# A change to a kernel

A Trainium2 kernel in raw Bass. Each change is traced through the code before it is run; then its result is given, and at the end why.

## The inputs

From the reference program:

~~~python
D_MODEL = 2048
BATCH = 1
SEQ = 256
DEPTH = 1
CHUNK = 64
PLE_DIM = 256
ATT_HEAD_DIM = 64
ATT_HEADS = D_MODEL // ATT_HEAD_DIM
ATT_KV_HEADS = ATT_HEADS // 8
WINDOW = 128
WIN_CHUNKS = WINDOW // CHUNK
ROPE_THETA = 10000.0
ATT_WIDTH = ATT_HEADS * ATT_HEAD_DIM
ATT_KV_WIDTH = ATT_KV_HEADS * ATT_HEAD_DIM
DN_KEY_DIM = 128
DN_VAL_DIM = 128
DN_HEADS = D_MODEL // DN_VAL_DIM
DN_QK_WIDTH = DN_HEADS * DN_KEY_DIM
DN_V_WIDTH = DN_HEADS * DN_VAL_DIM
DN_CONV_CH = 2 * DN_QK_WIDTH + DN_V_WIDTH
CONV_WIDTH = 4
D_FF = ((8 * D_MODEL + 3 * 256 - 1) // (3 * 256)) * 256
IN_SPLITS = (ATT_WIDTH, ATT_KV_WIDTH, ATT_KV_WIDTH, DN_QK_WIDTH, DN_QK_WIDTH, DN_V_WIDTH,
             DN_V_WIDTH, DN_HEADS, DN_HEADS, D_MODEL, D_MODEL)
IN_IS_VALUE = (False, False, True, False, False, True, False, False, False, False, False)
IN_WIDTH = sum(IN_SPLITS)
LN_EPS = 1e-5
RMS_EPS = 1e-6
L2_EPS = 1e-6
DEEPNORM_ALPHA = (2.0 * DEPTH) ** 0.25
~~~

The reference program's inputs, by name, type and shape:

~~~text
x: float32 [1, 256, 2048]
p: float32 [1, 1, 256, 256]
w_in: float32 [1, 2048, 14880]
b_in: float32 [1, 14880]
att_sinks: float32 [1, 32]
dn_conv_w: float32 [1, 4, 6144]
dn_a_log: float32 [1, 16]
dn_dt_bias: float32 [1, 16]
dn_norm_g: float32 [1, 128]
w_br_att: float32 [1, 2048, 2048]
w_br_dn: float32 [1, 2048, 2048]
w_out: float32 [1, 2048, 2048]
ln_mix_g: float32 [1, 2048]
ln_mix_b: float32 [1, 2048]
w_ffn_gate: float32 [1, 2048, 5632]
w_ffn_up: float32 [1, 2048, 5632]
w_ffn_down: float32 [1, 5632, 2048]
w_ple_gate: float32 [1, 2048, 2048]
b_ple_gate: float32 [1, 2048]
w_ple_proj: float32 [1, 256, 2048]
ln_ffn_g: float32 [1, 2048]
ln_ffn_b: float32 [1, 2048]
~~~

## The kernel

This version passes the check below. Parts that the changes do not touch are left out, as marked.

~~~python
from contextlib import ExitStack
import numpy as np
import concourse.bass as bass
from concourse import mybir
F32 = mybir.dt.float32
F32R = mybir.dt.float32r
ALU = mybir.AluOpType
ACT = mybir.ActivationFunctionType
AX = mybir.AxisListType
ds = bass.ds
P = 128
T = 256
TT = T // P
D = 2048
KT = D // P
CH = 64
NCH = T // CH
HEADS = 16
PAIRS = HEADS // 2
ATT_HEADS, HD, KV = 32, 64, 4
# ... lines 21 to 30 left out
AQ, AK, AV = 0, 2048, 2304
DQ, DK, DV, DZ = 2560, 4608, 6656, 8704
DB, GA, GB = 10752, 10784, 12832
# ... lines 34 to 45 left out
LEAD = 6
LEVELS = (1, 2, 4, 8, 16, 32)
C_IDENT, C_CUM, C_CAUSAL, C_ONES = 0, 128, 256, 384
C_NEGM = 512
C_NEGMT = C_NEGM + 128 * len(LEVELS)
C_COS = C_NEGMT + 128 * len(LEVELS)
C_SIN = C_COS + TT * 32
C_PREV = C_SIN + TT * 32
C_KEEP = C_PREV + PAIRS
C_SAME, C_SEL0, C_SEL1 = C_KEEP, C_KEEP + 128, C_KEEP + 256
# ... lines 56 to 64 stand in the diff
    return ONCE_OF[name][1] if name in ONCE_OF else v
SERIES = {"tanh": (0, 4), "a_level": (1, 5), "inverse": (0, 5), "inverse_t": (0, 6),
          "y_prod": (1, 5), "y_out": (1, 5), "x_prod": (1, 4), "xt_prod": (1, 5), "v_prod": (0, 4), "v_out": (0, 4),
          "o_prod": (0, 4), "rhs": (1, 3), "state": (0, 3), "ks_prod": (1, 3)}
def nth(name, n, p):
    first, count = SERIES[name]
    return count * p + n - first + 1
def constants():
# ... lines 73 to 76 left out
    c[:, C_IDENT:C_IDENT + P] = i == j
    c[:, C_CUM:C_CUM + P] = same & (i <= j)
    c[:, C_CAUSAL:C_CAUSAL + P] = np.where(same & (j <= i), 0.0, BIG)
# ... lines 80 to 95 left out
class Pos:
    def __init__(self, q, per=0, i=0):
        self.q, self.dyn = q, per * i
    def val(self, n, k=1):
        return (self.q + n) * k + self.dyn * k
    def slot(self, n):
        return (self.q + n) % RING
    def raw(self, n):
        u = (self.q + n) // 4
        return u % RAW, 16 * (u // RAW + 1) + self.dyn
def build(nc, A, out):
    ctx = ExitStack()
    with ctx:
        at = [nc.sbuf_base + (-nc.sbuf_base) % 32]
        def place(name, shape, dtype=F32, where=None):
            size = 4
            for n in shape[1:]:
                size *= n
            size += -size % 32
            top = at if where is None else where
            if size >= 1024:
                top[0] += -top[0] % 512
            off = top[0]
            top[0] += size
            assert off + size <= nc.sbuf_usable_end, (name, off, size)
            return nc.alloc_sbuf_tensor_at(name, shape, dtype, offset=off)
# ... lines 122 to 126 left out
        xh = place("xh", [P, KT, T], F32R)
        xl = place("xl", [P, KT, T], F32R)
# ... lines 129 to 131 left out
        qb_at = at[0]
        qbuf = place("qbuf", [P, PAIRS, 512])
# ... lines 134 to 136 left out
        cst = place("cst", [P, C_KEEP])
        bcol = place("bcol", [P, 97])
        cw = place("cw", [P, 4, 48])
        graw = place("graw", [P, TT, HEADS])
        gcol = place("gcol", [P, TT, HEADS])
        beta = place("beta", [P, TT, HEADS])
        bhalf = place("bhalf", [P, TT, HEADS])
        nbeg = place("nbeg", [P, TT, HEADS])
# ... lines 145 to 152 left out
        vall = place("vall", [P, PAIRS, 2, HD])
# ... lines 154 to 171 left out
        QK = place("QK", [P, 4, P])
        QKT = place("QKT", [P, 4, P])
        bv = place("bv", [P, 4, P])
        kd = place("kd", [P, 4, P])
        S = place("S", [P, 2, P])
# ... lines 177 to 179 left out
        pTE = place("pTE", [P, 512], where=o)
        pTO = place("pTO", [P, 512], where=o)
# ... lines 182 to 186 left out
        vS = place("vS", [P, 2, HD])
        sm = place("sm", [P, 8, 8])
        o = [odn_at]
        xrow = place("xrow", [P, TT, D], where=o)
        o = [ws_at]
        rowsA = place("rowsA", [P, 3, P], where=o)
        biasq = place("biasq", [P, 2560], where=o)
        krow = place("krow", [P, TT, 512], where=o)
# ... lines 195 to 208 stand in the diff
        gt = place("gt", [P, 2, 2, T], where=o)
        yt = place("yt", [P, 2, 2, T], where=o)
        o = [qb_at]
        merged = place("merged", [P, KT, T], where=o)
        o = [qb_at]
        res = place("res", [P, TT, D], where=o)
        hid_at = o[0]
        hh = place("hh", [P, FT, T], F32R, where=o)
        hl = place("hl", [P, FT, T], F32R, where=o)
        ff = place("ff", [P, 2, 2, T], where=o)
        o = [ws_at]
        lng = place("lng", [P, D], where=o)
        lnb = place("lnb", [P, D], where=o)
        pb = place("pb", [P, D], where=o)
        pg = place("pg", [P, 2, TT, 512], where=o)
        lns = place("lns", [P, TT, 32], where=o)
# ... lines 225 to 227 left out
        dense = ctx.enter_context(nc.psum_tensor("dense", [P, 4, 512], F32))
        C = ctx.enter_context(nc.psum_tensor("chain", [P, 4, 512], F32))
        sems = {}
        def sem(name):
            name = ONCE_OF[name][0] if name in ONCE_OF else name
            if name not in sems:
                sems[name] = ctx.enter_context(nc.semaphore(name))
            return sems[name]
# ... lines 236 to 250 left out
        def att_cols(b):
            return qbuf[:, 2 * (b // 2):2 * (b // 2) + 2, :].rearrange("p t (u c) -> p u t c", u=4)[
                :, 2 * (b % 2):2 * (b % 2) + 2]
        lnst_of = {1: lns, 2: lnst}
        w_in = A["w_in"][0]
# ... lines 256 to 258 left out
        @block.sync
        def _(sp):
            def load(pos, u, src, shape=(8, 256)):
                n = 4 * u
                slot, val = pos.raw(n)
                if (pos.q + n) // 4 >= RAW:
                    sp.wait_ge(sem("lo_ready"), pos.val(n - 4 * RAW + 4))
                dst = raw[:, slot, :shape[0] * shape[1]].rearrange("p (k n) -> p k n", k=shape[0])
# ... lines 267 to 277 stand in the diff
                        load(Pos(16 + 16 * e, 32, m), j,
                             rows_unit(w_in, 4 * j, ds(1024 * m + 512 * e, 512)), (4, 512))
            sp.wait_ge(sem("rows_out"), 1)
            v4 = vall[:].rearrange("p (g t) n d -> p g t n d", g=KV)
            kr = krow[:, :, 256:512].rearrange("p t (g d) -> p t g d", g=KV)
            sp.dma_start(v4[0:64, :, 1, 0, :], kr[64:128, 0, :, :]).then_inc(sem("v_moved"), 16)
            sp.dma_start(v4[64:128, :, 0, 0, :], kr[0:64, 0, :, :]).then_inc(sem("v_moved"), 16)
            sp.dma_start(v4[64:128, :, 1, 0, :], kr[0:64, 1, :, :]).then_inc(sem("v_moved"), 16)
            with sp.Fori(0, PAIRS) as i:
                for s, off in enumerate((DQ, DK, DV, DZ)):
                    for h in range(2):
                        load(Pos(4 * U_LOOP, 32, i), 2 * s + h, unit_cols(w_in, h, ds(off + 256 * i, 256)))
            for off, w, base in ((GA, A["w_br_att"][0], U_YA), (GB, A["w_br_dn"][0], U_YD)):
                with sp.Fori(0, 8) as j:
                    for h in range(2):
                        load(Pos(4 * base, 16, j), h, unit_cols(w_in, h, ds(32 * (8 * j + off // 32), 256)))
# ... lines 294 to 307 left out
            with sp.Fori(0, FF // 256) as f:
                for g, w in enumerate((A["w_ffn_gate"][0], A["w_ffn_up"][0])):
                    for h in range(2):
                        load(Pos(4 * U_FFN, 16, f), 2 * g + h, unit_cols(w, h, ds(256 * f, 256)))
            for c in range(4):
                for j in range(FT // 4):
                    load(Pos(4 * U_DOWN), (FT // 4) * c + j,
                         rows_unit(A["w_ffn_down"][0], 4 * j, slice(512 * c, 512 * c + 512)), (4, 512))
            for n in range(2 * TT):
                t, c = n // 2, slice(1024 * (n % 2), 1024 * (n % 2) + 1024)
                sp.wait_ge(sem("out_rows"), n + 1)
                sp.dma_start(out[0][t * P:(t + 1) * P, c], res[:, t, c]).then_inc(sem("stored"), 16)
            sp.wait_ge(sem("stored"), 16 * 2 * TT)
        @block.gpsimd
        def _(pool):
            pool.memset(kTall[:].rearrange("p (g t) n -> p g t n", t=TT)[:, :, 0, 0:64], 0.0).then_inc(sem("k_zero"), 1)
# ... lines 324 to 331 stand in the diff
            pool.dma_start(rowsA[0:64, 0, :], rows(b_in[DQ:DB])).then_inc(sem("rows_in"), 16)
            pool.dma_start(rowsA[64:96, 0, :], rows(b_in[GA:GB + D])).then_inc(sem("rows_in"), 16)
            pool.dma_start(rowsA[96:97, 0, :], A["dn_norm_g"][0:1]).then_inc(sem("rows_in"), 16)
            taps = A["dn_conv_w"][0].rearrange("j (t p) -> (j t) p", p=P)
            pool.dma_start(rowsA[:, 1, :], taps[0:128]).then_inc(sem("rows_in"), 16)
            pool.dma_start(rowsA[0:64, 2, :], taps[128:192]).then_inc(sem("rows_in"), 16)
            pool.dma_start(cst2[:], A["consts"][:, C_KEEP:C_END]).then_inc(sem("cst2_in"), 16)
            pool.dma_start(prow[:], A["p"][0, 0].rearrange("(t p) n -> p t n", p=P)).then_inc(sem("p_in"), 16)
            pool.dma_start(sinkraw[:], A["att_sinks"][0].partition_broadcast(P)).then_inc(sem("sink_in"), 16)
            with pool.Fori(0, PAIRS) as p:
# ... lines 342 to 347 left out
            pool.dma_start(res[:], A["x"][0].rearrange("(t p) n -> p t n", p=P)).then_inc(sem("res_in"), 16)
            pool.dma_start(lng[:], A["ln_mix_g"][0].partition_broadcast(P)).then_inc(sem("ln1_in"), 16)
            pool.dma_start(lnb[:], A["ln_mix_b"][0].partition_broadcast(P)).then_inc(sem("ln1_in"), 16)
            pool.dma_start(pb[:], A["b_ple_gate"][0].partition_broadcast(P)).then_inc(sem("pb_in"), 16)
            pool.wait_ge(sem("quarter_done"), 4 * U_DOWN)
            pool.dma_start(lng2[:], A["ln_ffn_g"][0].partition_broadcast(P)).then_inc(sem("ln2_in"), 16)
            pool.dma_start(lnb2[:], A["ln_ffn_b"][0].partition_broadcast(P)).then_inc(sem("ln2_in"), 16)
        @block.tensor
        def _(pe):
            def cols_quarter(pos, n, j, bank, mh, ml):
                pe.wait_ge(sem("lo_ready"), pos.val(n + 1))
                s = pos.slot(n)
                for kk in range(2):
                    k = 2 * j + kk
                    for f in range(2):
                        wh = hi[:, s, kk * 256 + f * P:kk * 256 + f * P + P]
                        wl = lo[:, s, kk * 256 + f * P:kk * 256 + f * P + P]
                        o = dense[:, bank + f, 0:T]
                        pe.matmul(o, wh, mh[:, k, :], start=(k == 0), stop=False)
                        pe.matmul(o, wh, ml[:, k, :], start=False, stop=False)
                        mm = pe.matmul(o, wl, mh[:, k, :], start=False, stop=(k == KT - 1))
                mm.then_inc(sem("quarter_done"), 1)
            def rows_quarter(pos, n, k, nk, bank, sh, sl):
                pe.wait_ge(sem("lo_ready"), pos.val(n + 1))
                s = pos.slot(n)
                for t in range(TT):
                    o = dense[:, bank + t, :]
                    ah, al = sh[:, k, t * P:t * P + P], sl[:, k, t * P:t * P + P]
                    pe.matmul(o, ah, hi[:, s, :], start=(k == 0), stop=False)
# ... lines 377 to 387 stand in the diff
                    for t in range(TT):
# ... lines 389 to 404 stand in the diff
            pe.transpose(C[:, 2, 0:64], rowsA[0:64, 2, :], cst[0:64, C_IDENT:C_IDENT + 64])
            pe.wait_ge(sem("p_in"), 16)
            for k in range(2):
# ... lines 408 to 418 stand in the diff
                pe.matmul(C[:, 0, 32 + 16 * t:48 + 16 * t], cst2[:, 0:P], r, start=True, stop=True)
                for b in range(2):
                    c = 2 * t + b
# ... lines 422 to 434 stand in the diff
                    tr = pe.transpose(C[:, 1 + g // 2, (2 * (g % 2) + t) * P:(2 * (g % 2) + t) * P + P],
                                      krot[:, t, g].rearrange("p a d -> p (a d)"), ident)
            tr.then_inc(sem("k_cols"), 1)
            def blk(m, x):
                return m[:, x, :]
            def norms(p):
                pe.wait_ge(sem("sqk"), p + 1)
                pe.matmul(C[:, 0, :], ones, flat(kh[:]), start=True, stop=True).then_inc(sem("ss_k"), 1)
# ... lines 443 to 446 left out
            def v_to_rows(p):
                pe.wait_ge(sem("silv"), p + 1)
                for h in range(2):
                    for t in range(TT):
                        tr = pe.transpose(C[:, 3, (2 * h + t) * P:(2 * h + t) * P + P], cv[:, h, t * P:t * P + P], ident)
                tr.then_inc(sem("v_rows"), 1)
            def kk_qk(p):
                pe.wait_ge(sem("khat"), p + 1)
                for x in range(4):
                    c = slice((x % 2) * P, (x % 2) * P + P)
                    mm = pe.matmul(C[:, 0, x * P:x * P + P], kh[:, x // 2, c], kh[:, x // 2, c], start=True, stop=True)
                mm.then_inc(sem("KK"), 1)
                pe.wait_ge(sem("qhat"), p + 1)
                for x in range(4):
                    c = slice((x % 2) * P, (x % 2) * P + P)
                    mm = pe.matmul(C[:, 1, x * P:x * P + P], qh[:, x // 2, c], kh[:, x // 2, c], start=True, stop=True)
                mm.then_inc(sem("QKp"), 1)
            def k_to_rows(p):
                pe.wait_ge(sem("bv"), p + 1)
                for h in range(2):
                    for t in range(TT):
                        tr = pe.transpose(C[:, 3, (2 * h + t) * P:(2 * h + t) * P + P], kh[:, h, t * P:t * P + P], ident)
                tr.then_inc(sem("k_rows"), 1)
            def turn_masks(p):
                pe.wait_ge(sem("A"), p + 1)
                for x in range(4):
                    tr = pe.transpose(C[:, 0, x * P:x * P + P], Am[:, x, :], ident)
                tr.then_inc(sem("A_t"), 1)
                pe.wait_ge(sem("QKm"), p + 1)
                for x in range(4):
                    tr = pe.transpose(C[:, 1, x * P:x * P + P], QK[:, x, :], ident)
                tr.then_inc(sem("QK_t"), 1)
            def inv_y(p, n):
                pe.wait_ge(sem("a_level"), nth("a_level", n, p))
                pe.wait_ge(sem("inverse"), nth("inverse", n - 1, p))
                for x in range(4):
                    mm = pe.matmul(C[:, 2, x * P:x * P + P], (tmp, tmu)[n % 2][:, x, :], Tm[:, x, :], start=True, stop=True)
                mm.then_inc(sem("y_prod"), 1)
            def inv_x(p, n):
                pe.wait_ge(sem("y_out"), nth("y_out", n, p))
                pe.wait_ge(sem("inverse_t"), nth("inverse_t", n - 1, p))
                if n < 5:
                    for x in range(4):
                        mm = pe.matmul(C[:, 0, x * P:x * P + P], Um[:, x, :], Ym[:, x, :], start=True, stop=True)
                    mm.then_inc(sem("x_prod"), 1)
                for x in range(4):
                    mm = pe.matmul(C[:, 1, x * P:x * P + P], Ym[:, x, :], Um[:, x, :], start=True, stop=True)
                mm.then_inc(sem("xt_prod"), 1)
            def scan_ks(p, c):
                b, R = c % 2, slice(CH * (c % 2), CH * (c % 2) + CH)
                pe.wait_ge(sem("state"), nth("state", c - 1, p))
                for h in range(2):
                    mm = pe.matmul(C[R, 1, h * P:h * P + P], kh[:, h, CH * c:CH * c + CH], S[:, h, :], start=True, stop=True)
                mm.then_inc(sem("ks_prod"), 1)
            def scan_v(p, c):
                R = slice(CH * (c % 2), CH * (c % 2) + CH)
# ... lines 503 to 506 left out
                for h in range(2):
                    x = 2 * h + c // 2
                    mm = pe.matmul(C[R, 2, h * P:h * P + P], Um[:, x, CH * (c % 2):CH * (c % 2) + CH],
                                   bv[:, x, :] if c == 0 else rr[:, h, :], start=True, stop=True)
                mm.then_inc(sem("v_prod"), 1)
            def scan_o(p, c, att):
# ... lines 513 to 518 left out
                for h in range(2):
# ... lines 520 to 523 left out
                    mm = pe.matmul(o, vn[R, h, :], QKT[R, x, CH * b:CH * b + CH], start=(c == 0), stop=True)
                if c < 3:
                    for h in range(2):
                        x = 2 * h + c // 2
                        mm = pe.matmul(C[:, 0, h * P:h * P + P], kd[R, x, :], vn[R, h, :], start=True, stop=True)
# ... lines 529 to 532 left out
            def att_q(i, chain):
# ... lines 534 to 536 left out
                for u in range(4):
                    tr = pe.transpose(C[:, 3, u * P:u * P + P], qr[:].rearrange("p h d -> p (h d)")[:, u * P:u * P + P], ident)
                tr.then_inc(sem("q_cols"), 1)
            def att_scores(i, n, b):
# ... lines 541 to 546 left out
                R = slice(64 * b, 64 * b + 64)
                for j in range(2):
                    r = 2 * b + j
                    mm = pe.matmul(C[:, 3, r * P:r * P + P], qT[R, n, 2 * j:2 * j + 2, :].rearrange("p a c -> p (a c)"),
                                   kS[R, CH * n:CH * n + P], start=True, stop=True)
                mm.then_inc(sem(f"sc{n}{b}"), 1)
            def att_turn(i, n):
# ... lines 554 to 557 left out
                for r in range(4):
                    tr = pe.transpose(C[:, 3, r * P:r * P + P], m[:, r, :], ident)
                tr.then_inc(sem(f"pt{n}"), 1)
            def att_pv(i):
                pe.wait_ge(sem("pTO"), i + 1)
                for n in range(2):
                    m = pTE if n == 0 else pTO
                    for b in range(2):
                        mm = pe.matmul(C[64 * b:64 * b + 64, 3, n * T:n * T + T], vS[:, n, :], m[:, b * T:b * T + T],
# ... lines 567 to 657 left out
            def p_product(pos):
                for n in range(4):
                    pe.wait_ge(sem("lo_ready"), pos.val(n + 1))
                    s = pos.slot(n)
                    for t in range(TT):
# ... lines 663 to 666 left out
                        mm = pe.matmul(o, a, lo[:, s, :], start=False, stop=(n >= 2))
                    mm.then_inc(sem("quarter_done"), 1)
            p_product(Pos(4 * U_PLE))
            for b in range(8):
# ... lines 671 to 674 left out
                for k in range(2):
                    for t in range(TT):
                        tr = pe.transpose(dense[:, b % 4, (2 * k + t) * P:(2 * k + t) * P + P],
# ... lines 678 to 698 left out
            for c in range(4):
# ... lines 700 to 705 left out
                for k in range(FT):
                    if c == 0:
                        pe.wait_ge(sem("hid_lo"), k // 2 + 1)
                    rows_quarter(Pos(4 * U_DOWN), FT * c + k, k, FT, 2 * ((c + 1) % 2), hh, hl)
        @block.scalar
        def _(act):
            def split(pos, n):
                slot, val = pos.raw(n)
                if (pos.q + n) % 4 == 0:
                    act.wait_ge(sem(f"raw_in{slot}"), val)
                if pos.q + n >= RING:
                    act.wait_ge(sem("quarter_done"), pos.val(n - RING + 1))
# ... lines 718 to 748 stand in the diff
            act.activation(dall[:].rearrange("p c h -> p (c h)"), C[:, 0, 64:128], ACT.Exp).then_inc(sem("dall"), 1)
            act.wait_ge(sem("k_cols"), due("k_cols"))
            act.wait_ge(sem("k_zero"), 1)
            for g in range(KV):
                c0 = (g % 2) * T
                act.activation(kTall[:, 2 * g, 64:192], C[:, 1 + g // 2, c0:c0 + 128],
                               ACT.Copy).then_inc(sem("kT_out"), 1)
                act.activation(kTall[:, 2 * g + 1, :], C[:, 1 + g // 2, c0 + 64:c0 + 256],
                               ACT.Copy).then_inc(sem("kT_out"), 1)
            def pad_in(i, s):
                for f in range(2):
                    if f == 0:
                        act.wait_ge(sem("quarter_done"), 4 * U_LOOP + 8 * (s + 1) + 32 * i)
# ... lines 762 to 765 left out
                        else:
                            act.wait_ge(sem("pad_zero"), due("pad_zero"))
# ... lines 768 to 782 left out
            def chain_k(k, p):
                if k == 0:
                    act.wait_ge(sem("quarter_done"), 4 * U_LOOP + 32 + 32 * p)
# ... lines 786 to 815 left out
                elif k in (15, 18, 21, 24):
                    c = (k - 15) // 3
                    R = slice(CH * (c % 2), CH * (c % 2) + CH)
# ... lines 819 to 821 left out
                    if c == 3:
                        act.wait_ge(sem("o_prod"), nth("o_prod", 3, p))
                        act.activation(flat(tmp[:]), C[:, 3, :], ACT.Square,
                                       scale=float(P) ** -0.5).then_inc(sem("sqo"), 1)
# ... lines 826 to 904 left out
                        act.wait_ge(sem("quarter_done"), pos.val(8 - LEAD))
# ... lines 906 to 919 left out
            act.wait_ge(sem("quarter_done"), 4 * U_YD)
# ... lines 921 to 927 left out
            act.wait_ge(sem("quarter_done"), 4 * U_OUT)
            for b in range(8):
                act.activation(flat(xh[:, 2 * b:2 * b + 2, :]), flat(merged[:, 2 * b:2 * b + 2, :]), ACT.Copy,
                               scale=0.5).then_inc(sem("m_hi"), 1)
# ... lines 932 to 943 left out
            for n in range(72):
                split(Pos(4 * U_PLE + LEAD), n)
                if n in (20, 36, 52, 71):
                    g = (20, 36, 52, 71).index(n)
                    act.wait_ge(sem("pgate"), g + 1)
                    act.activation(flat(pg[:, g % 2]), flat(pg[:, g % 2]), ACT.Tanh,
                                   scale=0.5).then_inc(sem("ptanh"), 1)
            def ffn_turn(f, n):
                pos = Pos(4 * U_FFN + LEAD, 16, f)
                for k in range(n):
                    split(pos, k)
                    if k == 7:
                        act.wait_ge(sem("quarter_done"), 4 * U_FFN + 8 + 16 * f)
# ... lines 957 to 959 left out
                    if k == 15:
                        act.wait_ge(sem("ff_prod"), f + 1)
                        act.activation(hh[:, ds(2 * f, 2), :], ff[:, 1], ACT.Copy).then_inc(sem("hid_hi"), 1)
# ... lines 963 to 966 left out
            for n in range(4 * FT - LEAD):
                split(Pos(4 * U_DOWN + LEAD), n)
# ... lines 969 to 971 left out
        def _(dve):
            def split(pos, n):
                slot = pos.raw(n)[0]
                dve.wait_ge(sem("hi_ready"), pos.val(n + 1))
                off = ((pos.q + n) % 4) * 512
                dve.tensor_tensor(lo[:, pos.slot(n), :], raw[:, slot, off:off + 512],
                                  hi[:, pos.slot(n), :].bitcast(F32), ALU.subtract).then_inc(sem("lo_ready"), 1)
            steps = {}
            def own(kind):
                steps[kind] = steps.get(kind, 0) + 1
# ... lines 982 to 1003 stand in the diff
                              ALU.mult).then_inc(sem("taps_in"), 1)
            dve.wait_ge(sem("p_hi"), due("p_hi"))
            dve.scalar_tensor_tensor(flat(pl[:]), C[:, 3, :], 0.5, flat(ph[:]).bitcast(F32), ALU.mult,
                                     ALU.subtract).then_inc(sem("p_lo"), 1)
            dve.tensor_scalar(ghalf[:], bcol[:, 96:97], 0.5, None, ALU.mult)
            dve.tensor_scalar(hbias[:], bcol[:, 64:96], 0.5, None, ALU.mult).then_inc(sem("halves"), 1)
            dve.wait_ge(sem("sink_in"), 16)
            for a in range(2):
                R = slice(64 * a, 64 * a + 64)
                for b in range(2):
                    src = sinkraw[R, :].rearrange("p (g j r) -> p g j r", g=KV, j=2)[:, :, :, 2 * a + b]
# ... lines 1015 to 1017 left out
            last.then_inc(sem("sinks_in"), 1)
            def gates_part(j):
                e, z, z2, acc = st[:, 4], st[:, 6], st[:, 7], st[:, 8]
                if j == 4:
                    dve.wait_ge(sem("eneg"), due("eneg"))
                    dve.tensor_scalar(st[:, 9], st[:, 1], 1.0, None, ALU.add).then_inc(sem(own("setup")), 1)
                    dve.wait_ge(sem("setup"), steps["setup"])
                    dve.reciprocal(beta[:], st[:, 9]).then_inc(sem(own("setup")), 1)
                    dve.wait_ge(sem("setup"), steps["setup"])
                    dve.tensor_scalar(bhalf[:], beta[:], 0.5, None, ALU.mult).then_inc(sem(own("setup")), 1)
                elif j == 5:
                    dve.wait_ge(sem("eabs"), due("eabs"))
                    dve.tensor_scalar(st[:, 9], e, 2.0, None, ALU.add).then_inc(sem(own("setup")), 1)
                    dve.wait_ge(sem("setup"), steps["setup"])
                    dve.reciprocal(st[:, 10], st[:, 9]).then_inc(sem(own("setup")), 1)
                    dve.wait_ge(sem("setup"), steps["setup"])
                    dve.tensor_tensor(z, e, st[:, 10], ALU.mult).then_inc(sem(own("setup")), 1)
                    dve.wait_ge(sem("setup"), steps["setup"])
                    dve.tensor_tensor(z2, z, z, ALU.mult).then_inc(sem(own("setup")), 1)
                    dve.wait_ge(sem("setup"), steps["setup"])
                    dve.tensor_scalar(acc, z2, 2.0 / 19, None, ALU.mult).then_inc(sem(own("setup")), 1)
                elif 6 <= j <= 13:
                    dve.wait_ge(sem("setup"), steps["setup"])
                    dve.scalar_tensor_tensor(acc, acc, 2.0 / (2 * (14 - j) + 1), z2, ALU.add,
                                             ALU.mult).then_inc(sem(own("setup")), 1)
                elif j == 14:
                    dve.wait_ge(sem("setup"), steps["setup"])
                    dve.scalar_tensor_tensor(acc, acc, 2.0, z, ALU.add, ALU.mult).then_inc(sem(own("setup")), 1)
                    dve.wait_ge(sem("setup"), steps["setup"])
                    dve.scalar_tensor_tensor(acc, st[:, 2], 0.0, acc, ALU.max, ALU.add).then_inc(sem(own("setup")), 1)
                    dve.wait_ge(sem("setup"), steps["setup"])
# ... lines 1049 to 1094 stand in the diff
            dve.memset(rr[:], 0.0)
            dve.memset(pad[:, :, 0:3], 0.0).then_inc(sem("pad_zero"), 1)
            dve.scalar_tensor_tensor(nbeg[:], st[:, 5], -1.0, beta[:], ALU.mult, ALU.mult).then_inc(sem("nbeg"), 1)
            def conv(i, k):
                n = k - 9
                if not 0 <= n < 24:
                    return
                s, j, f = n // 8, n % 8 // 2, n % 2
# ... lines 1103 to 1105 left out
                tap = cw[:, j, ds(16 * s + f + 2 * i, 1)]
                src = pad[:, f, j:j + T]
# ... lines 1108 to 1112 left out
                else:
                    dve.scalar_tensor_tensor(dst, src, tap, dst, ALU.mult, ALU.add).then_inc(sem(name), 1)
# ... lines 1115 to 1124 left out
            def chain_k(k, p):
# ... lines 1126 to 1156 left out
                    a.then_inc(sem("A"), 1)
# ... lines 1158 to 1160 left out
                    dve.wait_ge(sem("A"), p + 1)
# ... lines 1162 to 1178 left out
                elif k in (17, 20, 23):
                    c = (k - 14) // 3
                    R = slice(CH * (c % 2), CH * (c % 2) + CH)
# ... lines 1182 to 1204 left out
            def att_k(k, i):
                if k == 3:
# ... lines 1207 to 1209 left out
                    ts = flat(sO[:]).rearrange("p (h c) -> p h c", c=32)
                    cos = cst[:, ds(C_COS + 32 * t, 32)].unsqueeze(1).to_broadcast([P, 16, 32])
                    sin = cst[:, ds(C_SIN + 32 * t, 32)].unsqueeze(1).to_broadcast([P, 16, 32])
# ... lines 1213 to 1216 left out
                    ts = ts.rearrange("p (h a) c -> p h a c", a=2)
# ... lines 1218 to 1286 left out
                dve.wait_ge(sem("quarter_done"), 4 * U_YA + 16 + 16 * j)
# ... lines 1288 to 1300 left out
                dve.wait_ge(sem("quarter_done"), 4 * U_YD + 16 + 16 * j)
# ... lines 1302 to 1328 left out
            for c in range(4):
                for k in range(16):
                    split(Pos(4 * U_OUT + LEAD), 16 * c + k)
                dve.wait_ge(sem("quarter_done"), 4 * U_OUT + 16 * (c + 1))
                if c == 0:
                    dve.wait_ge(sem("res_in"), 16)
                b0 = 2 * ((c + 1) % 2)
# ... lines 1336 to 1353 left out
            def ple_gate(g):
                dve.wait_ge(sem("quarter_done"), 4 * U_PLE + GATE_AT[g] + 16)
                b0 = 2 * ((g + 1) % 2)
# ... lines 1357 to 1361 left out
                dve.wait_ge(sem("quarter_done"), 4 * U_PLE + P_AT[g // 2] + 4)
# ... lines 1363 to 1380 left out
                dve.wait_ge(sem("quarter_done"), 4 * U_FFN + 16 + 16 * f)
# ... lines 1382 to 1390 left out
            for c in range(4):
# ... lines 1392 to 1394 left out
                dve.wait_ge(sem("quarter_done"), 4 * U_DOWN + FT * (c + 1))
                b0 = 2 * ((c + 1) % 2)
# ... lines 1397 to 1411 left out
def kernel(**inputs):
# ... lines 1413 to 1417 left out
    A = {key[3:-5]: nc.dram_tensor(key, a.shape, mybir.dt.from_np(a.dtype), kind="ExternalInput").ap()
# ... lines 1419 to 1423 left out
~~~

## The check

Each version is built for the chip and then run in the instruction-level simulator with its race detector on. The run must end, and the outputs must be finite and agree with the reference within bounds. A version can fail by a data race, a semaphore race, a deadlock, NaN or inf, wrong values, a read of memory that it has not written, or a refusal by the build. The simulator fills memory that was never written with NaN and refuses most reads of bytes that still belong to an earlier tile.

## Change 1, to the kernel above

~~~diff
--- before.py
+++ after.py
@@ -56,9 +56,9 @@
 C_END = C_KEEP + 384
 ONCE = {
     "scalar_setup": ("wdb_hi", "ealog", "bcol", "p_hi", "eneg", "yabs", "eabs", "eg", "kdecs", "dall"),
-    "vector_setup": ("wdb_lo", "dbda_rows", "dt_sum", "taps_in", "p_lo", "halves", "sinks_in", "graw",
-                     "gcol_in", "gsums_out", "k_rot", "pad_zero", "nbeg"),
-    "tensor_setup": ("dbda", "set_cols", "gsums", "k_cols"),
+    "vector_setup": ("wdb_lo", "k_rot", "dbda_cols", "taps_in", "p_lo", "halves", "sinks_in", "dbda_rows", "dt_sum",
+                     "graw", "gcol_in", "gsums_out", "pad_zero", "nbeg"),
+    "tensor_setup": ("set_cols", "dbda", "dbda_t", "gsums", "k_cols"),
 }
 ONCE_OF = {name: (kind, n + 1) for kind, names in ONCE.items() for n, name in enumerate(names)}
 def due(name, v=1):
@@ -195,14 +195,17 @@
         krot = place("krot", [P, TT, KV, 2, HD], where=o)
         krt = place("krt", [P, TT, 16, 32], where=o)
         st = place("st", [P, 16, TT, HEADS], where=o)
-        wdb = place("wdb", [P, KT, 32], where=o)
-        wdbh = place("wdbh", [P, KT, 32], F32R, where=o)
-        wdbl = place("wdbl", [P, KT, 32], F32R, where=o)
+        wdb = place("wdb", [P, KT, P], where=o)
         cst2 = place("cst2", [P, C_END - C_KEEP], where=o)
         gbias = place("gbias", [P, 64], where=o)
         sinkraw = place("sinkraw", [P, ATT_HEADS], where=o)
         prow = place("prow", [P, TT, PLE], where=o)
         dbda = place("dbda", [P, TT, 32], where=o)
+        dbT = place("dbT", [P, T], where=o)
+        dbcol = place("dbcol", [P, 1], where=o)
+        o = [qb_at]
+        wdbh = place("wdbh", [P, KT, P], F32R, where=o)
+        wdbl = place("wdbl", [P, KT, P], F32R, where=o)
         o = [ws_at]
         bh = place("bh", [P, KT, T], F32R, where=o)
         bl = place("bl", [P, KT, T], F32R, where=o)
@@ -267,11 +270,12 @@
                 sp.dma_start(dst, src).then_inc(sem(f"raw_in{slot}"), 16)
             def rows_unit(w, k0, col):
                 return w[P * k0:P * k0 + 512, col].rearrange("(k p) n -> p k n", p=P)
-            sp.dma_start(cst[:], A["consts"][:, 0:C_KEEP]).then_inc(sem("cst_in"), 16)
+            sp.dma_start(cst[:, 0:P], A["consts"][:, 0:P]).then_inc(sem("ident_in"), 16)
             for t in range(TT):
                 sp.dma_start(xrow[:, t, :], A["x"][0][t * P:(t + 1) * P]).then_inc(sem(f"x_in{t}"), 16)
             for j in range(4):
                 load(Pos(0), j, rows_unit(w_in, 4 * j, slice(AK, AK + 512)), (4, 512))
+            sp.dma_start(cst[:, P:C_KEEP], A["consts"][:, P:C_KEEP]).then_inc(sem("cst_in"), 16)
             with sp.Fori(0, 2) as m:
                 for e in range(2):
                     for j in range(4):
@@ -324,8 +328,10 @@
             pool.memset(vall[:].rearrange("p (g t) n d -> p g t n d", t=TT)[0:64, :, 0, 0, :], 0.0).then_inc(sem("v_zero"), 1)
             b_in = A["b_in"][0]
             rows = lambda v: v.rearrange("(r p) -> r p", p=P)
-            pool.dma_start(wdb[:], w_in[:, DB:DB + 32].rearrange("(k p) n -> p k n", p=P)).then_inc(sem("wdb_in"), 16)
-            pool.dma_start(gbias[:, 0:32], b_in[DB:DB + 32].partition_broadcast(P)).then_inc(sem("g_in"), 16)
+            pool.wait_ge(sem("x_in0"), 16)
+            pool.wait_ge(sem("x_in1"), 16)
+            pool.dma_start(wdb[:], w_in[:, DB:DB + P].rearrange("(k p) n -> p k n", p=P)).then_inc(sem("wdb_in"), 16)
+            pool.dma_start(dbcol[0:32, :], b_in[DB:DB + 32].rearrange("(p n) -> p n", n=1)).then_inc(sem("g_in"), 16)
             pool.dma_start(gbias[:, 32:48], A["dn_a_log"][0].partition_broadcast(P)).then_inc(sem("g_in"), 16)
             pool.dma_start(gbias[:, 48:64], A["dn_dt_bias"][0].partition_broadcast(P)).then_inc(sem("g_in"), 16)
             pool.dma_start(biasq[:], b_in[0:2560].partition_broadcast(P)).then_inc(sem("bq_in"), 16)
@@ -377,11 +383,7 @@
                     pe.matmul(o, al, hi[:, s, :], start=False, stop=False)
                     mm = pe.matmul(o, ah, lo[:, s, :], start=False, stop=(k == nk - 1))
                 mm.then_inc(sem("quarter_done"), 1)
-            pe.wait_ge(sem("cst_in"), 16)
-            for b in range(8):
-                if b == 0:
-                    for t in range(TT):
-                        pe.wait_ge(sem(f"x_in{t}"), 16)
+            def x_to_cols(b):
                 if b >= 4:
                     pe.wait_ge(sem("x_lo"), b - 3)
                 for k in range(2):
@@ -389,16 +391,19 @@
                         tr = pe.transpose(C[:, b % 4, (2 * k + t) * P:(2 * k + t) * P + P],
                                           xrow[:, t, (2 * b + k) * P:(2 * b + k) * P + P], ident)
                 tr.then_inc(sem("x_cols"), 1)
-            pe.wait_ge(sem("wdb_lo"), due("wdb_lo"))
-            pe.wait_ge(sem("x_lo"), 8)
+            pe.wait_ge(sem("ident_in"), 16)
             for t in range(TT):
-                for k in range(KT):
-                    o = C[:, 0, 32 * t:32 * t + 32]
-                    ah, al = xh[:, k, t * P:t * P + P], xl[:, k, t * P:t * P + P]
-                    pe.matmul(o, ah, wdbh[:, k, :], start=(k == 0), stop=False)
-                    pe.matmul(o, al, wdbh[:, k, :], start=False, stop=False)
-                    mm = pe.matmul(o, ah, wdbl[:, k, :], start=False, stop=(k == KT - 1))
-            mm.then_inc(sem("dbda"), 1)
+                pe.wait_ge(sem(f"x_in{t}"), 16)
+            for b in range(4):
+                x_to_cols(b)
+            for j in range(16):
+                if j % 2 == 0:
+                    pe.wait_ge(sem("x_lo"), j // 2 + 1)
+                rows_quarter(Pos(0), j, j, 16, 0, xh, xl)
+                if j in (1, 3, 5):
+                    x_to_cols(4 + j // 2)
+                if j == 5:
+                    x_to_cols(7)
             pe.wait_ge(sem("rows_in"), 80)
             pe.transpose(C[:, 1, 0:97], rowsA[0:97, 0, :], cst[0:97, C_IDENT:C_IDENT + 97])
             pe.transpose(C[:, 1, 128:256], rowsA[:, 1, :], ident)
@@ -408,11 +413,30 @@
                 for t in range(TT):
                     tr = pe.transpose(C[:, 3, (2 * k + t) * P:(2 * k + t) * P + P], prow[:, t, k * P:k * P + P], ident)
             tr.then_inc(sem("set_cols"), 1)
-            for j in range(16):
-                rows_quarter(Pos(0), j, j, 16, 0, xh, xl)
+            pe.wait_ge(sem("wdb_lo"), due("wdb_lo"))
+            for k in range(KT):
+                o = C[:, 0, 0:T]
+                pe.matmul(o, wdbh[:, k, :], xh[:, k, :], start=(k == 0), stop=False)
+                pe.matmul(o, wdbh[:, k, :], xl[:, k, :], start=False, stop=False)
+                mm = pe.matmul(o, wdbl[:, k, :], xh[:, k, :], start=False, stop=(k == KT - 1))
+            mm.then_inc(sem("dbda"), 1)
+            def q_rows(m, e):
+                if e == 1:
+                    pe.wait_ge(sem("rows_out"), 2 * m + 1)
+                elif m == 1:
+                    pe.wait_ge(sem("rows_out"), 2)
+                for j in range(16):
+                    rows_quarter(Pos(16 + 16 * e + 32 * m), j, j, 16, 2 * ((1 + e) % 2), xh, xl)
+                    if m == 0 and e == 0 and j == 1:
+                        pe.wait_ge(sem("dbda_cols"), due("dbda_cols"))
+                        for t in range(TT):
+                            tr = pe.transpose(C[:, 0, T + 32 * t:T + 32 * t + 32], dbT[0:32, t * P:t * P + P],
+                                              cst[0:32, C_IDENT:C_IDENT + 32])
+                        tr.then_inc(sem("dbda_t"), 1)
+            q_rows(0, 0)
             pe.wait_ge(sem("graw"), due("graw"))
+            pe.wait_ge(sem("cst_in"), 16)
             pe.wait_ge(sem("cst2_in"), 16)
-            pe.wait_ge(sem("p_lo"), due("p_lo"))
             for t in range(TT):
                 r = graw[:, t, :]
                 pe.matmul(C[:, 0, 16 * t:16 * t + 16], cst[:, C_CUM:C_CUM + P], r, start=True, stop=True)
@@ -422,13 +446,11 @@
                     mm = pe.matmul(C[:, 0, 64 + 16 * c:80 + 16 * c], cst2[:, P + P * b:2 * P + P * b], r,
                                    start=True, stop=True)
             mm.then_inc(sem("gsums"), 1)
-            with pe.Fori(0, 2) as m:
-                for e in range(2):
-                    if e == 1:
-                        pe.wait_ge(sem("rows_out"), 2 * m + 1)
-                    for j in range(16):
-                        rows_quarter(Pos(16 + 16 * e, 32, m), j, j, 16, 2 * ((1 + e) % 2), xh, xl)
-                pe.wait_ge(sem("rows_out"), 2 * m + 2)
+            q_rows(0, 1)
+            q_rows(1, 0)
+            q_rows(1, 1)
+            pe.wait_ge(sem("rows_out"), 4)
+            pe.wait_ge(sem("p_lo"), due("p_lo"))
             pe.wait_ge(sem("k_rot"), due("k_rot"))
             for g in range(KV):
                 for t in range(TT):
@@ -718,31 +740,32 @@
                 off = ((pos.q + n) % 4) * 512
                 act.activation(hi[:, pos.slot(n), :], raw[:, slot, off:off + 512],
                                ACT.Copy).then_inc(sem("hi_ready"), 1)
-            act.wait_ge(sem("wdb_in"), 16)
-            act.activation(wdbh[:], wdb[:], ACT.Copy).then_inc(sem("wdb_hi"), 1)
             for b in range(8):
                 act.wait_ge(sem("x_cols"), b + 1)
                 act.activation(flat(xh[:, 2 * b:2 * b + 2, :]), C[:, b % 4, :], ACT.Copy).then_inc(sem("x_hi"), 1)
-            for n in range(LEAD):
-                split(Pos(0), n)
+                if b < LEAD:
+                    split(Pos(0), b)
+            for j in range(16):
+                split(Pos(LEAD), j)
+                if j == 5:
+                    act.wait_ge(sem("wdb_in"), 16)
+                    act.activation(wdbh[:], wdb[:], ACT.Copy).then_inc(sem("wdb_hi"), 1)
             act.wait_ge(sem("g_in"), 48)
             act.activation(st[:, 0, 0, :], gbias[:, 32:48], ACT.Exp).then_inc(sem("ealog"), 1)
             act.wait_ge(sem("set_cols"), due("set_cols"))
             act.activation(bcol[:], C[:, 1, 0:97], ACT.Copy).then_inc(sem("bcol"), 1)
             act.activation(flat(ph[:]), C[:, 3, :], ACT.Copy, scale=0.5).then_inc(sem("p_hi"), 1)
-            for j in range(16):
-                split(Pos(LEAD), j)
-                if j == 3:
-                    act.wait_ge(sem("dbda_rows"), due("dbda_rows"))
-                    act.activation(st[:, 1], dbda[:, :, 0:16], ACT.Exp, scale=-1.0).then_inc(sem("eneg"), 1)
-                    act.wait_ge(sem("dt_sum"), due("dt_sum"))
-                    act.activation(st[:, 3], st[:, 2], ACT.Abs).then_inc(sem("yabs"), 1)
-                    act.wait_ge(sem("yabs"), due("yabs"))
-                    act.activation(st[:, 4], st[:, 3], ACT.Exp, scale=-1.0).then_inc(sem("eabs"), 1)
-            with act.Fori(0, 2) as m:
+            for m in range(2):
                 for e in range(2):
                     for j in range(16):
-                        split(Pos(16 + 16 * e + LEAD, 32, m), j)
+                        split(Pos(16 + 16 * e + 32 * m + LEAD), j)
+                        if m == 0 and e == 0 and j == 3:
+                            act.wait_ge(sem("dbda_rows"), due("dbda_rows"))
+                            act.activation(st[:, 1], dbda[:, :, 0:16], ACT.Exp, scale=-1.0).then_inc(sem("eneg"), 1)
+                            act.wait_ge(sem("dt_sum"), due("dt_sum"))
+                            act.activation(st[:, 3], st[:, 2], ACT.Abs).then_inc(sem("yabs"), 1)
+                            act.wait_ge(sem("yabs"), due("yabs"))
+                            act.activation(st[:, 4], st[:, 3], ACT.Exp, scale=-1.0).then_inc(sem("eabs"), 1)
             act.wait_ge(sem("gsums_out"), due("gsums_out"))
             act.activation(st[:, 5], gcol[:], ACT.Exp).then_inc(sem("eg"), 1)
             act.activation(kdecs[:], st[:, 6], ACT.Exp).then_inc(sem("kdecs"), 1)
@@ -982,22 +1005,44 @@
                 return kind
             for k, v in enumerate((4 * L2_EPS, P * 4 * L2_EPS, RMS_EPS, LN_EPS)):
                 dve.memset(epsc[:, k:k + 1], v)
-            dve.wait_ge(sem("wdb_hi"), due("wdb_hi"))
-            dve.tensor_tensor(wdbl[:], wdb[:], wdbh[:].bitcast(F32), ALU.subtract).then_inc(sem("wdb_lo"), 1)
             for b in range(8):
                 dve.wait_ge(sem("x_hi"), b + 1)
                 dve.tensor_tensor(flat(xl[:, 2 * b:2 * b + 2, :]), C[:, b % 4, :],
                                   flat(xh[:, 2 * b:2 * b + 2, :]).bitcast(F32), ALU.subtract).then_inc(sem("x_lo"), 1)
-            for n in range(LEAD):
-                split(Pos(0), n)
+                if b < LEAD:
+                    split(Pos(0), b)
+            for j in range(16):
+                split(Pos(LEAD), j)
+                if j == 5:
+                    dve.wait_ge(sem("wdb_hi"), due("wdb_hi"))
+                    dve.tensor_tensor(wdbl[:], wdb[:], wdbh[:].bitcast(F32), ALU.subtract).then_inc(sem("wdb_lo"), 1)
+            dve.wait_ge(sem("quarter_done"), 16)
+            dve.wait_ge(sem("bq_in"), 16)
+            dve.scalar_tensor_tensor(krow[:], dense[:, 0:2, :], 1.0,
+                                     biasq[:, AK:AK + 512].unsqueeze(1).to_broadcast([P, TT, 512]), ALU.mult,
+                                     ALU.add).then_inc(sem("rows_out"), 1)
+            dve.wait_ge(sem("rows_out"), 1)
+            dve.wait_ge(sem("v_zero"), 1)
+            dve.wait_ge(sem("cst_in"), 16)
+            for t in range(TT):
+                q = krow[:, t, 0:256].rearrange("p (h c) -> p h c", c=32)
+                cos = cst[:, C_COS + 32 * t:C_COS + 32 * t + 32].unsqueeze(1).to_broadcast([P, 2 * KV, 32])
+                sin = cst[:, C_SIN + 32 * t:C_SIN + 32 * t + 32].unsqueeze(1).to_broadcast([P, 2 * KV, 32])
+                dve.tensor_tensor(krt[:, t, 0:8], q, cos, ALU.mult).then_inc(sem(own("setup")), 1)
+                dve.tensor_tensor(krt[:, t, 8:16], q, sin, ALU.mult).then_inc(sem(own("setup")), 1)
+                dve.wait_ge(sem("setup"), steps["setup"])
+                tc = krt[:, t, 0:8].rearrange("p (h a) c -> p h a c", a=2)
+                ts = krt[:, t, 8:16].rearrange("p (h a) c -> p h a c", a=2)
+                for d in range(2):
+                    dve.tensor_tensor(krot[:, t, :, d, 0:32], tc[:, :, 0], ts[:, :, 1], ALU.subtract)
+                    dve.tensor_tensor(krot[:, t, :, d, 32:64], tc[:, :, 1], ts[:, :, 0], ALU.add)
+            dve.tensor_scalar(vall[:, :, 1, :].rearrange("p (g t) d -> p t g d", t=TT),
+                              krow[:, :, 256:512].rearrange("p t (g d) -> p t g d", g=KV), 1.0, None,
+                              ALU.mult).then_inc(sem("k_rot"), 1)
             dve.wait_ge(sem("dbda"), due("dbda"))
             dve.wait_ge(sem("g_in"), 48)
-            dve.tensor_tensor(dbda[:], C[:, 0, 0:64].rearrange("p (t n) -> p t n", t=TT),
-                              gbias[:, 0:32].unsqueeze(1).to_broadcast([P, TT, 32]),
-                              ALU.add).then_inc(sem("dbda_rows"), 1)
-            dve.wait_ge(sem("dbda_rows"), due("dbda_rows"))
-            dve.tensor_tensor(st[:, 2], dbda[:, :, 16:32], gbias[:, 48:64].unsqueeze(1).to_broadcast([P, TT, 16]),
-                              ALU.add).then_inc(sem("dt_sum"), 1)
+            dve.tensor_scalar(dbT[0:32, :], C[0:32, 0, 0:T], dbcol[0:32, 0:1], None,
+                              ALU.add).then_inc(sem("dbda_cols"), 1)
             dve.wait_ge(sem("bcol"), due("bcol"))
             dve.tensor_scalar(cw[:].rearrange("p j t -> p (j t)")[:, 0:128], C[:, 1, 128:256], 1.0, None, ALU.mult)
             dve.tensor_scalar(cw[:].rearrange("p j t -> p (j t)")[:, 128:192], C[:, 2, 0:64], 1.0, None,
@@ -1049,46 +1094,35 @@
                     dve.wait_ge(sem("ealog"), due("ealog"))
                     dve.scalar_tensor_tensor(graw[:], acc, -1.0, st[:, 0, 0:1, :].to_broadcast([P, TT, HEADS]),
                                              ALU.mult, ALU.mult).then_inc(sem("graw"), 1)
-            for j in range(16):
-                split(Pos(LEAD), j)
-                gates_part(j)
-            dve.wait_ge(sem("quarter_done"), 16)
-            dve.wait_ge(sem("bq_in"), 16)
-            dve.scalar_tensor_tensor(krow[:], dense[:, 0:2, :], 1.0,
-                                     biasq[:, AK:AK + 512].unsqueeze(1).to_broadcast([P, TT, 512]), ALU.mult,
-                                     ALU.add).then_inc(sem("rows_out"), 1)
-            dve.wait_ge(sem("gsums"), due("gsums"))
-            dve.tensor_scalar(gcol[:].rearrange("p t h -> p (t h)"), C[:, 0, 0:32], 1.0, None,
-                              ALU.mult).then_inc(sem("gcol_in"), 1)
-            dve.wait_ge(sem("gcol_in"), due("gcol_in"))
-            dve.tensor_tensor(st[:, 6].rearrange("p t h -> p (t h)"), C[:, 0, 32:64],
-                              gcol[:].rearrange("p t h -> p (t h)"), ALU.subtract).then_inc(sem("gsums_out"), 1)
-            dve.wait_ge(sem("rows_out"), 1)
-            dve.wait_ge(sem("v_zero"), 1)
-            for t in range(TT):
-                q = krow[:, t, 0:256].rearrange("p (h c) -> p h c", c=32)
-                cos = cst[:, C_COS + 32 * t:C_COS + 32 * t + 32].unsqueeze(1).to_broadcast([P, 2 * KV, 32])
-                sin = cst[:, C_SIN + 32 * t:C_SIN + 32 * t + 32].unsqueeze(1).to_broadcast([P, 2 * KV, 32])
-                dve.tensor_tensor(krt[:, t, 0:8], q, cos, ALU.mult).then_inc(sem(own("setup")), 1)
-                dve.tensor_tensor(krt[:, t, 8:16], q, sin, ALU.mult).then_inc(sem(own("setup")), 1)
-                dve.wait_ge(sem("setup"), steps["setup"])
-                tc = krt[:, t, 0:8].rearrange("p (h a) c -> p h a c", a=2)
-                ts = krt[:, t, 8:16].rearrange("p (h a) c -> p h a c", a=2)
-                for d in range(2):
-                    dve.tensor_tensor(krot[:, t, :, d, 0:32], tc[:, :, 0], ts[:, :, 1], ALU.subtract)
-                    dve.tensor_tensor(krot[:, t, :, d, 32:64], tc[:, :, 1], ts[:, :, 0], ALU.add)
-            dve.tensor_scalar(vall[:, :, 1, :].rearrange("p (g t) d -> p t g d", t=TT),
-                              krow[:, :, 256:512].rearrange("p t (g d) -> p t g d", g=KV), 1.0, None,
-                              ALU.mult).then_inc(sem("k_rot"), 1)
-            with dve.Fori(0, 2) as m:
+            def gate_sums():
+                dve.wait_ge(sem("gsums"), due("gsums"))
+                dve.tensor_scalar(gcol[:].rearrange("p t h -> p (t h)"), C[:, 0, 0:32], 1.0, None,
+                                  ALU.mult).then_inc(sem("gcol_in"), 1)
+                dve.wait_ge(sem("gcol_in"), due("gcol_in"))
+                dve.tensor_tensor(st[:, 6].rearrange("p t h -> p (t h)"), C[:, 0, 32:64],
+                                  gcol[:].rearrange("p t h -> p (t h)"), ALU.subtract).then_inc(sem("gsums_out"), 1)
+            for m in range(2):
                 for e in range(2):
-                    pos = Pos(16 + 16 * e, 32, m)
+                    pos = Pos(16 + 16 * e + 32 * m)
                     for j in range(16):
-                        split(Pos(16 + 16 * e + LEAD, 32, m), j)
+                        split(Pos(16 + 16 * e + 32 * m + LEAD), j)
+                        if m == 0 and e == 0:
+                            if j == 2:
+                                dve.wait_ge(sem("dbda_t"), due("dbda_t"))
+                                dve.tensor_scalar(dbda[:], C[:, 0, T:T + 64].rearrange("p (t n) -> p t n", t=TT), 1.0,
+                                                  None, ALU.mult).then_inc(sem("dbda_rows"), 1)
+                                dve.wait_ge(sem("dbda_rows"), due("dbda_rows"))
+                                dve.tensor_tensor(st[:, 2], dbda[:, :, 16:32],
+                                                  gbias[:, 48:64].unsqueeze(1).to_broadcast([P, TT, 16]),
+                                                  ALU.add).then_inc(sem("dt_sum"), 1)
+                            gates_part(j)
+                        if m == 0 and e == 1 and j == 4:
+                            gate_sums()
                     dve.wait_ge(sem("quarter_done"), pos.val(16))
                     b0 = 2 * ((1 + e) % 2)
-                    dve.scalar_tensor_tensor(qbuf[:, ds(4 * m + 2 * e, 2), :], dense[:, b0:b0 + 2, :], 1.0,
-                                             biasq[:, ds(1024 * m + 512 * e, 512)].unsqueeze(1).to_broadcast([P, TT, 512]),
+                    dve.scalar_tensor_tensor(qbuf[:, 4 * m + 2 * e:4 * m + 2 * e + 2, :], dense[:, b0:b0 + 2, :], 1.0,
+                                             biasq[:, 1024 * m + 512 * e:1024 * m + 512 * e + 512].unsqueeze(
+                                                 1).to_broadcast([P, TT, 512]),
                                              ALU.mult, ALU.add).then_inc(sem("rows_out"), 1)
             dve.wait_ge(sem("eg"), due("eg"))
             dve.wait_ge(sem("rows_out"), 5)
~~~

### Trace

1. The diff in order.
- ONCE: new orders for `vector_setup` and `tensor_setup`, with `dbda_cols` and `dbda_t` added.
- Placement: `wdb` becomes [P,16,128], `wdbh`/`wdbl` move to `qb_at`, and `dbT` and `dbcol` are new.
- sync: `cst` is loaded in two parts, `ident_in` and `cst_in`.
- gpsimd: waits on `x_in0/1`, a 128-column `wdb` load, and `dbcol` in place of `gbias[:, 0:32]`.
- tensor: `x_to_cols` interleaved with the K/V quarters, a column-form dbda product in C bank 0, a transpose back, unrolled `q_rows`, and the `p_lo` wait moved.
- scalar: splits spread through the x loop, `wdb_hi` at j 5, gate activations moved to the first q pass.
- vector: the matching move, k rotation earlier, `gate_sums` at m=0, e=1, j=4.

2. Do the shared counters match issue order? Scalar issues wdb_hi, ealog, bcol, p_hi, eneg, yabs, eabs, eg, kdecs, dall, which is the tuple. Vector issues wdb_lo 1, k_rot 2, dbda_cols 3, taps_in 4, p_lo 5, halves 6, sinks_in 7, dbda_rows 8, dt_sum 9, graw 10 (j=14), gcol_in 11, gsums_out 12, pad_zero 13, nbeg 14. Tensor issues set_cols 1, dbda 2, dbda_t 3, gsums 4, k_cols 5. All agree. `own("setup")` counts in program order, so the rotation moving ahead of the gates keeps each wait on the latest value.

3. Space. From `ws_at`, taken 512-aligned: rowsA to 1536, biasq 11776, krow 15872, krot 19968, krt 24064, st 26112, wdb 34304, cst2 35840, gbias 36096, sinkraw 36224, prow from 36352 to 38400, dbda 38656, dbT 38912 to 39936, dbcol 39968. `bh`, `bl`, `gt`, `yt` from the same base reach 40960, so the old layout already goes further. At `qb_at`, wdbh and wdbl take 8192 each, 16384 in all, exactly `qbuf`, with the same 512 alignment. They do not reach past `qbuf`.

4. Can `qbuf` be overwritten while the dbda matmuls read `wdbh`? The first `qbuf` write waits `quarter_done` 32. PE issues dbda before quarter 16, and the Trainium skill's tensor engine page says matmuls complete in program order. Quarter 31's increment covers them. The subtraction reading `wdbh` is covered too, since PE waited `wdb_lo`. Closed.

5. x transposes. b=0..3 fill C banks 0..3. b=4 goes to bank 0 after quarter 1 and waits `x_lo` 1; b=5 waits 2; b=6 and b=7 after quarter 5 wait 3 and 4. ACT and DVE have both left the bank by then, since `x_lo` follows `x_hi`. Quarter j reads block j//2 and waits `x_lo` j//2+1: j=0 waits 1, j=8 waits 5, j=14 waits 8. Every xh/xl column is written before its read. The open accumulations sit in dense 0 and 1, so the transposes' `has_written` clearing in C does not touch them.

6. Does this interleave deadlock? `x_cols` 5 needs quarters 0 and 1, whose splits ACT and DVE issue at b=0 and b=1, before they wait for b=4. `x_cols` 6 needs quarters 2 and 3, split at b=2 and 3. `x_cols` 7 needs quarters 4 and 5, split at b=4 and 5, and b=5 waits only `x_cols` 6. The cycle does not form.

7. RING and RAW stand in left-out lines. The passing loop `Pos(16 + 16 * e, 32, m)` adds 32 to the raw semaphore per trip of 8 units. Since `raw` adds 16 per RAW units, that fits RAW = 4. Slot reuse with a 32-quarter trip fits RING = 8, which LEAD 6 also suits. Static Pos(48) gives u=12, slot 0, value 64; dynamic q=16 with dyn=32 gives slot 0, value 32+32=64. Unrolling changes no value, and sync's remaining Fori still agrees.

8. Middle of setup. ACT split 11 (j=5) needs `quarter_done` 4, then `wdb_in`. The pool issues that load after x arrives, dependent on nothing later. DVE then makes `wdb_lo`. ACT's last split before the gate work, 21, needs 14 quarters, none of which needs dbda. PE finishes 16 quarters, makes set_cols from `rows_in` 80 (five loads) and `p_in`, then dbda. Bank 0 is free because j=14 waited `x_lo` 8. DVE reaches `dbda` after k_rot, whose `cst_in` load is issued by sync after four units. Their possible wait is only on early `lo_ready`.

9. New operands. `w_in[:, DB:DB + P]` ends at 10880, inside IN_WIDTH. The product is 128 output partitions by 256 fp32, half a bank. `dbT[0:32]` is C's first 32 rows plus `dbcol[0:32,0:1]`, whose load is in `g_in` 48: dbcol and two gbias loads. Rows 32..127 hold other columns' products and are never used. The transpose reads [32,128] with a 32×32 identity and writes [128,32] at columns 256 and 288, matching the DVE view `T:T + 64`. `gbias[:, 0:32]` has no remaining printed reader.

10. First q pass. PE does quarters 16 and 17 with `lo_ready` up to 22 available, then waits `dbda_cols`, which DVE issued before its q splits. DVE at j=2 splits 24, for which ACT needs `quarter_done` 17, and PE reaches 18 before the transpose. ACT at j=3 splits 25 (needs 18), then waits `dbda_rows` and `dt_sum`, both already issued at j=2. DVE j=4 splits 26 only after ACT's block, then takes `eneg`; `eabs` is there for j=5. At j=14, split 36 needs 29 quarters while PE runs to 32 before waiting `graw`. No cycle.

11. `gate_sums` comes after split 42, for which ACT needs 35 quarters. PE issues gsums after quarter 31 and q_rows(0,1) follows, waiting only `rows_out` 1. gsums overwrites bank 0 after `graw`, which is later than DVE's own observed `dbda_rows`. `dall` reads bank 0 only after `gsums_out`, so ACT and DVE do not meet there.

12. Dense banks. rows_out counts krow 1, q00 2, q01 3, q10 4, q11 5. q01 in banks 0,1 waits 1; q10 in banks 2,3 waits 2; q11 waits 3; the tail waits 4, as the removed Fori did last. Each matches the evacuation of its banks.

13. Moved waits. PE before gsums no longer waits `p_lo`, but gsums touches only bank 0. The wait stands before the k transposes into banks 1 and 2. The identity part of `cst` has `ident_in`. PE waits `cst_in` before C_CUM, and DVE before the cosines. The rotation keeps its `rows_out` 1, `v_zero` and `setup` waits.

14. `memset(rr)` may fall on shifted setup buffers, since its placement is left out. wdb, cst2, prow, dbT and dbda have all been read by then, through waits DVE has passed. Nothing found fails. The riskiest new access is `wdbh`/`wdbl` inside `qbuf`'s bytes, closed by `dve.wait_ge(sem("quarter_done"), pos.val(16))`. The forecast is a pass, with the left-out placements as residual doubt.

Verdict before the run: it passes the check (chance of passing: 86 in 100).

### Result

The version passed the check. It also gave the right result on a Trainium2 chip.

## Why change 1 passed

A near version deadlocked:

~~~text
DeadlockException: Deadlock detected!
simulate(): machine quiescent with 54 timeline(s) still parked — deadlock:
  core 0 I-10650: parked on SemWait { wait: SyncWait { sync_type: semaphore, id: 108, ant_name: Some("lo_ready"), wait_mode: sem_ge_reg, wait_value: None, wait_reg: Some("SP_tmp_166") }, receive_overhead_ns: 0 }
  core 0 I-627: parked on SemWait { wait: SyncWait { sync_type: semaphore, id: 122, ant_name: Some("ATc"), wait_mode: sem_ge_reg, wait_value: None, wait_reg: Some("Pool_tmp_624") }, receive_overhead_ns: 35 }
[cut]
~~~

From that version to this one:

~~~diff
--- before.py
+++ after.py
@@ -401,6 +401,8 @@
                     pe.wait_ge(sem("x_lo"), j // 2 + 1)
                 rows_quarter(Pos(0), j, j, 16, 0, xh, xl)
-                if j % 2 == 1 and j < 8:
+                if j in (1, 3, 5):
                     x_to_cols(4 + j // 2)
+                if j == 5:
+                    x_to_cols(7)
             pe.wait_ge(sem("rows_in"), 80)
             pe.transpose(C[:, 1, 0:97], rowsA[0:97, 0, :], cst[0:97, C_IDENT:C_IDENT + 97])
~~~

The most fragile place is the new interleave of x transposes with the first K/V quarters. ACT runs `act.wait_ge(sem("x_cols"), b + 1)` and then `split(Pos(0), b)` only `if b < LEAD`. With LEAD 6, only quarters 0 to 5 are split inside the x loop. Quarter 6 is split by `split(Pos(LEAD), j)`, after ACT has passed its wait for `x_cols` 8. DVE has the same order.

PE must therefore raise `x_cols` to 8 before it needs `lo_ready` 7. `if j == 5:` with `x_to_cols(7)` does that: it follows quarter 5, which needs only `lo_ready` 6. Its wait for `x_lo` 4 guards reuse of C bank 3 and is met from block 3.

The near version called `x_to_cols(7)` after quarter 7. PE then waited at quarter 6 for `lo_ready` 7, ACT waited for `x_cols` 8 before the split that leads to it, and DVE waited for `x_hi` 8. That is a cycle on every schedule.

The printed message shows SP parked on `lo_ready`, likely in its Fori of loads, and Pool parked on `ATc`. Both are probably downstream; the PE, ACT and DVE entries are not in the printed part. The rule comes from the code: each engine issues in program order, so a wait cannot depend on a later instruction of its own queue.

The trace in hindsight. The forecast was right. Steps 5 and 6 decide it: step 5 places b=7 after quarter 5, and step 6 checks the splits against `x_cols`. Step 6 stops at "`x_cols` 7 needs quarters 4 and 5" and never tests `x_cols` 8, the value the near version made unreachable, so its closing is incomplete though the conclusion holds. Step 14 ranks the `qbuf` overlay as riskiest instead.

The recounted values agree, among them split 42 needing 35 quarters and `dbcol` ending at 39968.

Step 7 inferred RAW = 4 and RING = 8 from partly hidden constants, and steps 8, 10 and 11 rest on that. Step 3 assumed the alignment of `ws_at`. Step 14 guessed around the placement of `rr`. The pass in the simulator and the right chip result settle these doubts for the tested run.

To carry over. When transposes are interleaved with quarters whose operands are split ahead by a fixed lead, check the last transposes too: each must be issued before the first quarter whose split comes after the wait for that transpose on the splitting engines.
